# A change to a kernel

A Trainium2 kernel in raw Bass. Each change is traced through the code before it is run; then its result is given, and at the end why.

## The inputs

From the reference program:

~~~python
D_MODEL = 2048
BATCH = 1
SEQ = 256
DEPTH = 1
DEC_BATCH = 8
DEC_SEQ = 8
PAST_LEN = 256
PAGE_SIZE = 128
MIX_W = D_MODEL
NSA_W = MIX_W // 2
POOL_W = MIX_W - NSA_W
HEAD_DIM = 64
N_HEADS = NSA_W // HEAD_DIM
N_KV = 4
GROUP = N_HEADS // N_KV
KV_W = N_KV * HEAD_DIM
CMP_BLOCK = 32
CMP_STRIDE = 16
SEL_BLOCK = 64
SEL_TOP = 16
WINDOW = 512
Q_BLOCK = 64
POOL_SIZES = (2, 4, 8, 16)
N_POOL = len(POOL_SIZES)
POOL_GW = POOL_W // N_POOL
POOL_BUF = max(POOL_SIZES) - 1
PEER_HEADS = 8
PEER_QDIM = 256
N_KEYS = 128
N_EXPERTS = N_KEYS * N_KEYS
PEER_TOPK = 16
PEER_TBLOCK = 128
IN_COLS = NSA_W + 3 * 2 * KV_W + 3 * N_HEADS + POOL_W
EPS = 1e-6
NEG = -1e30
FORCE_BONUS = 1e4
kernel_name = 'hymba_nsa_pool_peer_step'
~~~

The reference program's inputs, by name, type and shape:

~~~text
x_prompt: float32 [1, 256, 2048]
x_sample: float32 [8, 8, 2048]
cache_kv_cmp: float32 [20, 128, 2, 4, 64]
cache_kv_slc: float32 [20, 128, 2, 4, 64]
cache_kv_win: float32 [8, 256, 2, 4, 64]
state_pool: float32 [8, 15, 1024]
page_table: int32 [8, 2]
c_prompt: float32 [1, 2048]
c_sample: float32 [8, 2048]
w_ada: float32 [2048, 12288]
b_ada: float32 [12288]
g_norm1: float32 [2048]
g_norm2: float32 [2048]
w_in: float32 [2048, 3632]
w_out: float32 [2048, 2048]
g_qnorm: float32 [64]
g_knorm: float32 [3, 64]
cmp_pe: float32 [2, 32, 4, 64]
w_cmp: float32 [2, 4, 32, 64, 64]
w_pool: float32 [4, 256, 256]
pool_scale: float32 [1024]
peer_wq: float32 [2048, 2048]
peer_subkeys: float32 [2, 8, 128, 128]
peer_u: float32 [16384, 2048]
peer_v: float32 [16384, 2048]
~~~

## The kernel

This version passes the check below. Parts that the changes do not touch are left out, as marked.

~~~python
import numpy as np
import concourse.bass as bass
from concourse import mybir
from contextlib import ExitStack
F32 = mybir.dt.float32
I32 = mybir.dt.int32
U32 = mybir.dt.uint32
ALU = mybir.AluOpType
ACT = mybir.ActivationFunctionType
X_AXIS = mybir.AxisListType.X
D = 2048
NK = D // 128
TP = 256
DB, DT = 8, 8
TS = DB * DT
TOK = TP + TS
TILES = 3
PAST, PAGE = 256, 128
HD, NKV, GROUP = 64, 4, 4
NH = NKV * GROUP
NSA_W = NH * HD
KVW = NKV * HD
POOL_W = D - NSA_W
POOL_SIZES = (2, 4, 8, 16)
POOL_GW = POOL_W // 4
POOL_BUF = 15
CMP_BLOCK, CMP_STRIDE = 32, 16
NC_ = (TP - CMP_BLOCK) // CMP_STRIDE + 1
NS_C = DB * NC_
NSEQ = DB + 2
IN_COLS = NSA_W + 6 * KVW + 3 * NH + POOL_W
COL_C, COL_S, COL_W = NSA_W, NSA_W + 2 * KVW, NSA_W + 4 * KVW
COL_GL = NSA_W + 6 * KVW
COL_U = COL_GL + 3 * NH
PH, PK, TOPK = 8, 128, 16
HP = 2 * PH
EPS = 1e-6
SC_QK = HD ** -0.5
MASKED = -1e30
NSLOT = 8
N_LOW, NSLOT_LOW = 10, 5
N_PHYS = (DB * (PAST // PAGE) * 5) // 4
WORDS = 53208
NROW = 6
GROUPS = [[0], [1, 2]]
KV_PAUSE, OUT_PAUSE, WQ_PAUSE = 2, 7, 12
LOOP_ROW0 = 2 * 128 - NROW
SECTION = 512
KP = 4
C_ID, C_BLK, C_SELF, C_SELT, C_FOLD, C_IOTA, C_VALID, C_PAGE, C_ROW9 = 0, 128, 256, 280, 536, 600, 616, 618, 619
C_N = 620
def constants():
    c = np.zeros((128, C_N), np.float32)
    p = np.arange(128)
    c[p, C_ID + p] = 1.0
    c[:, C_BLK:C_BLK + 128] = (p[:, None] // 64 == p[None, :] // 64) / 64.0
# ... lines 57 to 62 left out
            c[32 * j + (m % TS) // DT, C_SELT + 128 + m] = 1.0
    c[DB + 1, C_SELT:C_SELT + 256] = 1.0
    c[p, C_FOLD + p % 64] = 1.0
    c[:, C_IOTA:C_IOTA + 16] = np.arange(16)
    c[:, C_VALID] = p >= CMP_BLOCK - 1
    c[:, C_VALID + 1] = 1.0
    c[:, C_PAGE] = p
    c[DB + 1, C_ROW9] = 1.0
    slopes = (2.0 ** (-8.0 * np.arange(1, NH + 1) / NH)).astype(np.float32)
    inv = 1.0 / SC_QK
    q, k = np.arange(128), np.arange(256)
    dist = (128 + q[:, None] - k[None, :])
    bias = np.where(dist[:, None] >= 0, -inv * slopes[None, :, None] * dist[:, None], MASKED)
# ... lines 76 to 117 left out
def build(nc, I, O, scratch):
    ctx = ExitStack()
    with ctx:
        arena = ctx.enter_context(nc.sbuf_tensor("arena", [128, WORDS], F32))
        PS = ctx.enter_context(nc.psum_tensor("PS", [128, 8, 512], F32))
        def sem(name):
            return ctx.enter_context(nc.semaphore(name))
        def view(at, *dims):
            n = int(np.prod(dims))
            v = arena[:, at:at + n]
            if len(dims) == 1:
                return v
            names = "abcde"[:len(dims)]
            return v.rearrange(f"p ({' '.join(names)}) -> p {' '.join(names)}",
                               **{k: d for k, d in zip(names[1:], dims[1:])})
        R_MOD, R_RING, R_H, R_Z, R_P = 0, 12288, 28672, 34816, 45816
# ... lines 134 to 136 left out
        Z = view(R_Z, TILES, IN_COLS)
        X = view(R_Z, TILES, D)
        at = [R_P]
        def keep(*dims):
            v = view(at[0], *dims)
            at[0] += int(np.prod(dims))
            return v
        cst = keep(C_N)
# ... lines 145 to 167 left out
        KC = keep(2, 9 * NC_)
        VCp = keep(256)
        stat = keep(40)
        b1T = stat[:, 0:2 * NK]
        qkr = keep(3, 24)
        mxv, nm, sm = keep(2, 4), keep(2, 4), keep(2, 4)
        gates_s = keep(DB, 3)
        pgf = keep(16)
        pgi = keep(16).bitcast(I32)
        pgx = keep(16).bitcast(I32)
        vg_at = at[0]
        VK = keep(TILES, 2, KVW)
        GK = keep(TILES, 3 * NH)
        biasC = keep(2, 16, NC_)
        PC = keep(2, 16, NC_)
        biasCS = view(vg_at + TILES * (2 * KVW + 3 * NH), DB, NS_C)
# ... lines 184 to 192 left out
        QT = view(R_MOD, 8, TP)
        QTs = view(R_MOD + 8 * TP, 2, DB, 4 * DT)
        KT = view(R_MOD + 8 * TOK, 2, 2, TOK)
        VCs = view(R_MOD + 8 * TOK + 4 * TOK, 256)
        CT = view(R_RING, 4, NSEQ, 256)
        WC = [view(R_RING + 10240, 2, CMP_BLOCK, HD), view(R_H, 2, CMP_BLOCK, HD)]
        cpage = view(R_RING + 14336, 4, 512)
        sq_z = view(R_H + 4096, 24, HD)
        VCT = view(R_H + 4096, 2, 9 * NC_)
# ... lines 202 to 204 left out
        past_u = view(R_RING + 10240, POOL_W)
        WP = view(R_RING + 11264, 4, 2, POOL_GW)
        DTt = view(R_RING + 5120, 8, TOK)
        g2b = view(R_RING + 7680, D)
        OT = view(R_H, NK, 3 * 128)
        biasP = view(R_Z, NH, 256)
        Pp = view(R_Z + 4096, 2, 2, 512)
        PTp = view(R_Z + 6144, 2, 1280)
        biasS = view(R_Z, DB, PAST + TS)
        kpage = [view(o, 2, 2, KVW) for o in (R_Z + 2560, R_Z + 3584, R_Z + 9968)]
        vpage = [view(o, 2, 2, KVW) for o in (R_MOD, R_MOD + 1024)]
        KTb = view(R_Z + 4608, 2, 2, 2, 256)
        Ps = view(R_Z + 6656, 2, 760)
# ... lines 218 to 231 left out
        def x1(t):
            return X1_0 if t == 0 else X1_12[:, t - 1]
        def h2(t):
            return H2_0 if t == 0 else H2_12[:, t - 1]
        def scratch_of(group):
            base = R_RING if group == 0 else R_Z
            n = len(GROUPS[group])
            sc = view(base, n, HP, PK)
            o = base + n * 2048
            k = o + 4096
            return dict(sc=sc, cand=view(o, PH, TOPK, TOPK), onehot=view(o + 2048, PH, TOPK, TOPK),
                        val1=view(k, HP, TOPK), idx1=view(k + 256, HP, TOPK).bitcast(U32), idx1f=view(k + 512, HP, TOPK),
                        val2=view(k + 768, PH, TOPK), idx2=view(k + 896, PH, TOPK).bitcast(U32), ab_i=view(k + 1024, 2, PH, TOPK).bitcast(U32),
                        ab_f=view(k + 1280, 2, PH, TOPK), picked=view(k + 1536, 2, PH, TOPK))
        s_cst, s_cin, s_x, s_sk, s_gain = sem("consts_in"), sem("cond_in"), sem("x_in"), sem("subkeys_in"), sem("gains_in")
        s_piece = [sem(f"piece_in{i}") for i in range(NSLOT)]
        s_piece2 = [sem(f"second_piece_in{i}") for i in range(4)]
        s_free = sem("piece_used")
        s_sig, s_cps, s_cT = sem("cond_exp"), sem("cond_T_psum"), sem("cond_T_ready")
        s_adaC, s_bada = sem("ada_copied"), sem("bias_ada_in")
        s_sq, s_ms, s_rt, s_rs, s_xn = sem("squares"), sem("mean_sq"), sem("root"), sem("rstd"), sem("x_normed")
        s_gT, s_gTc = sem("gain_T_psum"), sem("gain_T")
        s_m1, s_m1c = sem("mod1_psum"), sem("mod1_ready")
        s_xt, s_hA, s_hD = sem("x_T_psum"), sem("h_prompt_ready"), sem("h_sample_ready")
        s_zA, s_zD = sem("z_tiles12_ready"), sem("z_tile0_ready")
        s_gexp, s_zms, s_zrt, s_norm = sem("gate_exp"), sem("z_mean_sq"), sem("z_root"), sem("qk_normed")
        s_wc, s_pe, s_ctz, s_pt_in, s_pgx = sem("w_cmp_in"), sem("cmp_pe_in"), sem("cmp_zeroed"), sem("page_table_in"), sem("page_rows")
        s_cpage = [sem(f"cmp_page_in{i}") for i in range(4)]
        s_ct, s_ctc, s_cmp = sem("cmp_T_psum"), sem("cmp_T"), sem("cmp_psum")
        s_kc1, s_kcm, s_kc2, s_kc3, s_kc = sem("kc_squares"), sem("kc_mean"), sem("kc_meaned"), sem("kc_root"), sem("kc_ready")
        s_vct, s_vcp, s_vc = sem("vc_T"), sem("vc_psum"), sem("vc_ready")
        s_qt, s_qtA, s_qtD = sem("qk_T_psum"), sem("q_T"), sem("k_T")
        s_plin, s_dp, s_dt, s_yp, s_yo = sem("pool_in"), sem("pool_d_psum"), sem("pool_d"), sem("pool_y_psum"), sem("pool_y")
        s_bp, s_bc, s_bs = sem("bias_prompt_in"), sem("bias_cmp_in"), sem("bias_sample_in")
        s_csc, s_cmx, s_cex, s_pc = sem("cmp_scores"), sem("cmp_shifted"), sem("cmp_exp"), sem("cmp_probs")
        s_S, s_mx, s_exp, s_pn = sem("scores"), sem("row_max"), sem("exps"), sem("probs")
        s_T, s_TA, s_TD, s_o, s_oc = sem("probs_T_psum"), sem("probs_T_a"), sem("probs_T_d"), sem("out_psum"), sem("out_ready")
        s_kpage = [sem(f"key_pages_in{i}") for i in range(3)]
        s_vpage = [sem(f"value_pages_in{i}") for i in range(2)]
        s_a2 = sem("scale2_with_gain")
# ... lines 272 to 276 left out
        s_zout = sem("z_outputs_stored")
# ... lines 278 to 294 left out
        def link(ins):
            n_link[0] += 1
            ins.then_inc(dve_chain, 1)
            nc.vector.wait_ge(dve_chain, n_link[0])
        def wait(eng, s, n):
            if n > 0:
                eng.wait_ge(s, n)
        ADA_N = 6 * D // SECTION
        ADA_FIRST = 8
# ... lines 304 to 308 left out
        IN_SEC = [0, 512, COL_C, COL_S, COL_W, COL_U, COL_U + 512]
        NIN = len(IN_SEC)
        ADA_WITH = [3, 3] + [2] * 5
        pieces = [("ada", s, p) for s in range(ADA_FIRST) for p in range(4)]
# ... lines 313 to 320 left out
        n_early = len(pieces)
        for group in range(2):
            pieces += [("out", n, p, group) for n in range(4) for p in range(4)]
            pieces += [("wq", n, p, group) for n in range(4) for p in range(4)]
        n_first = n_early + 32
        index = {p: i for i, p in enumerate(pieces)}
        slot_no = [i % NSLOT if i < n_early - N_LOW else (i - n_early + N_LOW) % NSLOT_LOW if i < n_early
                   else (i - n_early) % 4 if i < n_first else NSLOT + (i - n_first) % 4 for i in range(len(pieces))]
        count, arrived, former, last_in = [0] * (NSLOT + 4), [], [], [-1] * (NSLOT + 4)
        for i, p in enumerate(pieces):
            k = slot_no[i]
            count[k] += 32 if p[0] == "out" and p[2] < 2 else 16
            arrived.append(count[k])
            former.append(last_in[k])
# ... lines 335 to 337 left out
        def slot(i):
            k = slot_no[i]
            return (ring[:, k], s_piece[k]) if k < NSLOT else (ring2[:, k - NSLOT], s_piece2[k - NSLOT])
        def used(eng, kind, n, p=3, *group):
            eng.wait_ge(s_free, index[(kind, n, p, *group)] + 1)
        gl_w = view(R_RING + slot_no[index[("gl", 0, 0)]] * KP * SECTION, NK, 48)
        def load_piece(eng, i):
            kind, n, p = pieces[i][:3]
            dst, done = slot(i)
            wait(eng, s_free, former[i] + 1)
            cols = slice(n * SECTION, (n + 1) * SECTION)
            if kind == "ada":
                eng.dma_start(dst, w_ada_v[:, KP * p:KP * p + KP, cols]).then_inc(done, 16)
            elif kind == "in":
                eng.dma_start(dst, w_in_v[:, KP * p:KP * p + KP, IN_SEC[n]:IN_SEC[n] + SECTION]).then_inc(done, 16)
            elif kind == "wq":
                eng.dma_start(dst, w_wq_v[:, KP * p:KP * p + KP, cols]).then_inc(done, 16)
            elif kind == "gl":
                eng.dma_start(gl_w, w_in_v[:, :, COL_GL:COL_GL + 48]).then_inc(done, 16)
            elif p < 2:
                for gi in range(2):
                    eng.dma_start(dst[64 * gi:64 * gi + 64], w_out_nsa[p, gi, :, :, cols]).then_inc(done, 16)
            else:
                eng.dma_start(dst, w_out_pool[:, KP * (p - 2):KP * (p - 2) + KP, cols]).then_inc(done, 16)
        CBLK = [("page", m // 2, m % 2) for m in range(16)] + [("prompt", DB, 0), ("prompt", DB, 1), ("pe", DB + 1, 0)]
        b_ada = I["b_ada"].rearrange("(a n) -> a n", a=1)
        b_row = slice(DB + 1, DB + 2)
        N_ZOUT = 6 + 2 + 1 + 2 * DB
        UNITS = [(t, gp, r) for t in range(2) for gp in range(2) for r in range(4)]
        SPANS = [(0, 320), (320, 640), (640, 760)]
        PHASES = [("u", 0), ("v", 0), ("u", 1), ("u", 2), ("v", 1), ("v", 2)]
        NROWS = [128, 128, 64]
        BASE = [sum(NROWS[t] for _, t in PHASES[:i]) for i in range(len(PHASES))]
        N_INLINE = 2
        LOOP_BASE = BASE[N_INLINE]
        def z_half(n, half):
            cols = slice(256 * half, 256 * half + 256)
            z = Z[0:TS, 2, IN_SEC[n]:IN_SEC[n] + SECTION]
            p = PS[64 * half:64 * half + 64, 3 * (n % 2) + 2, cols]
            if n >= 2:
                return z[:, cols], p
            return z.rearrange("p (r gi d) -> p gi r d", r=4, gi=2)[:, half], p.rearrange("p (r d) -> p r d", r=4)
        def z_section(t, n):
            v = Z[:, t, IN_SEC[n]:IN_SEC[n] + SECTION]
            return v.rearrange("p (r gi d) -> p gi r d", r=4, gi=2) if n < 2 else v
        def in_bank(t, n):
            v = PS[:, 3 * (n % 2) + t, :]
            return v.rearrange("p (gi r d) -> p gi r d", gi=2, r=4) if n < 2 else v
        block = ctx.enter_context(nc.Block())
        @block.sync
        def _(sp):
            sp.dma_start(cin[0:DB, :], I["c_sample"]).then_inc(s_cin, 16)
            sp.dma_start(cin[DB:DB + 1, :], I["c_prompt"]).then_inc(s_cin, 16)
            sp.dma_start(cst, I["k_const"]).then_inc(s_cst, 16)
            for i in range(n_early):
                load_piece(sp, i)
                if i == 4:
# ... lines 395 to 404 left out
                        sp.dma_start(gkc[64 * gi:64 * gi + 64, :], I["g_knorm"][0].rearrange("(d a) -> d a", a=1)).then_inc(s_gain, 16)
                    sp.dma_start(sk_raw, I["peer_subkeys"].rearrange("p h k d -> k (p h) d")).then_inc(s_sk, 16)
                    sp.dma_start(biasC.rearrange("p a b c -> p (a b c)"), I["k_bias_c"]).then_inc(s_bc, 16)
            sp.wait_ge(s_adaC, ADA_N)
            sp.dma_start(mod[b_row, 2 * D:6 * D], b_ada[:, 2 * D:6 * D]).then_inc(s_bada, 16)
            wc = I["w_cmp"].rearrange("c (gp gi) l d e -> c gi gp d l e", gi=2)
            for c in range(2):
                if c == 0:
                    sp.wait_ge(s_free, max(last_early[5:7]) + 1)
                else:
                    sp.wait_ge(s_free, n_early)
                    sp.wait_ge(s_ct, 12)
                for gi in range(2):
                    for gp in range(2):
                        sp.dma_start(WC[c][64 * gi:64 * gi + 64, gp], wc[c, gi, gp]).then_inc(s_wc, 16)
            for c in range(2):
                sp.dma_start(pe_raw[0:CMP_BLOCK, c * 256:(c + 1) * 256], I["cmp_pe"][c].rearrange("l g d -> l (g d)")).then_inc(s_pe, 16)
            sp.wait_ge(s_ct, 16)
            sp.dma_start(poolB.rearrange("p a b -> p (a b)"), I["k_pool"]).then_inc(s_plin, 16)
            sp.wait_ge(s_cmp, 1)
            sp.dma_start(past_u[0:DB * POOL_BUF, :], I["state_pool"].rearrange("b s c -> (b s) c")).then_inc(s_plin, 16)
            for i in range(4):
                sp.dma_start(WP[:, i], I["w_pool"][i].rearrange("(c p) e -> p c e", p=128)).then_inc(s_plin, 16)
            sp.wait_ge(s_cmp, 2)
            sp.dma_start(g2b, I["g_norm2"].rearrange("(a d) -> a d", a=1).to_broadcast([128, D])).then_inc(s_g2in, 16)
            sp.wait_ge(s_yp, 8)
            sp.wait_ge(s_zout, 16 * N_ZOUT)
            sp.dma_start(biasP.rearrange("p a b -> p (a b)"), I["k_bias"]).then_inc(s_bp, 16)
            sp.wait_ge(s_a2, 1)
            for i in range(n_early, n_early + 4):
                load_piece(sp, i)
            sp.dma_start(X1_0, I["x_prompt"][0, 0:128, :]).then_inc(s_x1in, 16)
            for i in range(n_early + 4, n_first):
                load_piece(sp, i)
            sp.wait_ge(s_oc, 16)
            sp.dma_start(biasS.rearrange("p a b -> p (a b)"), I["k_bias_s"]).then_inc(s_bs, 16)
            sp.dma_start(biasCS.rearrange("p a b -> p (a b)"), I["k_bias_cs"]).then_inc(s_bs, 16)
            slc_rows = I["cache_kv_slc"].rearrange("n s c g d -> (n s) c (g d)")
            win_rows = I["cache_kv_win"].rearrange("b (j s) c g d -> b s j c (g d)", j=2)
            sp.wait_ge(s_pt_in, 16)
            def cached(b, c, dst, done):
                for j in range(2):
                    page = sp.value_load(pgi[0:1, 2 * b + j:2 * b + j + 1], min_val=0, max_val=N_PHYS - 1)
                    sp.dma_start(dst[:, 0, j, :], slc_rows[bass.ds(page * PAGE, PAGE), c, :]).then_inc(done, 16)
                sp.dma_start(dst[:, 1], win_rows[b, :, :, c, :]).then_inc(done, 16)
            cached(0, 0, kpage[0], s_kpage[0])
# ... lines 451 to 472 left out
        def _(pool):
            pool.dma_start(pgi, I["page_table"].rearrange("(a b) j -> a (b j)", a=1).to_broadcast([128, 16])).then_inc(s_pt_in, 16)
            used(pool, "in", 0, 0)
            pool.dma_start(O["win_sample"][:, 0:PAST - DT].rearrange("b s c g d -> b (s c g d)"),
                           I["cache_kv_win"][:, DT:PAST].rearrange("b s c g d -> b (s c g d)")).then_inc(s_out, 16)
            pool.dma_start(O["pool_sample"][:, 0:POOL_BUF - DT, :], I["state_pool"][:, DT:POOL_BUF, :]).then_inc(s_out, 16)
            cmp_rows = I["cache_kv_cmp"].rearrange("n s c g d -> (n s) (c g d)")
            pool.wait_ge(s_pgx, 1)
            pool.wait_ge(s_free, last_early[7] + 1)
            for m in range(16):
                if m == 4:
                    pool.wait_ge(s_free, n_early)
                    nc.gpsimd.memset(CT[:, :, DB + 1, :], 0.0).then_inc(s_ctz, 1)
                wait(pool, s_ct, m - 3)
                pool.indirect_dma_start(out=cpage[:, m % 4, :], out_offset=None, in_=cmp_rows,
                                        in_offset=bass.IndirectOffsetOnAxis(ap=pgx[:, m:m + 1], axis=0)).then_inc(s_cpage[m % 4], 16)
            pool.wait_ge(s_norm, 1)
            for t in range(2):
                for name, col in (("cmp_prompt", COL_C), ("slc_prompt", COL_S), ("win_prompt", COL_W)):
                    pool.dma_start(O[name][0, t * 128:(t + 1) * 128].rearrange("s c g d -> s (c g d)"), Z[:, t, col:col + 512]).then_inc(s_zout, 16)
            for name, col in (("cmp_sample", COL_C), ("slc_sample", COL_S)):
                pool.dma_start(O[name].rearrange("b t c g d -> (b t) (c g d)"), Z[0:TS, 2, col:col + 512]).then_inc(s_zout, 16)
            pool.dma_start(O["pool_prompt"][0], Z[128 - POOL_BUF:128, 1, COL_U:COL_U + POOL_W]).then_inc(s_zout, 16)
            for b in range(DB):
                pool.dma_start(O["win_sample"][b, PAST - DT:PAST].rearrange("s c g d -> s (c g d)"), Z[b * DT:b * DT + DT, 2, COL_W:COL_W + 512]).then_inc(s_zout, 16)
            for b in range(DB):
                pool.dma_start(O["pool_sample"][b, POOL_BUF - DT:POOL_BUF, :], Z[b * DT:b * DT + DT, 2, COL_U:COL_U + POOL_W]).then_inc(s_zout, 16)
            pool.dma_start(scratch, GK[0:TS, 2, :]).then_inc(s_gso, 16)
            pool.wait_ge(s_gso, 16)
# ... lines 502 to 506 left out
            for ph, (kind, t) in enumerate(PHASES[:N_INLINE]):
                ids = eid[:, t].rearrange("p a b -> p (a b)")
                for r in range(NROWS[t]):
                    k = BASE[ph] + r
                    wait(pool, s_rowfree, k - NROW + 1)
                    pool.indirect_dma_start(out=rows_ring[:, k % NROW, :], out_offset=None, in_=tables[kind],
                                            in_offset=bass.IndirectOffsetOnAxis(ap=ids[:, r:r + 1], axis=0)).then_inc(s_row[k % NROW], 16)
            for ph, (kind, t) in list(enumerate(PHASES))[N_INLINE:]:
                done = BASE[ph] - LOOP_BASE
                with pool.Fori(0, NROWS[t] // 16, 1) as it:
                    for half in range(2):
                        pool.wait_ge(s_idx, it * 2 + (done // 8 + half + 1))
                        for s in range(8):
                            pool.wait_ge(s_rowfree, it * 16 + (BASE[ph] + half * 8 + s - 7))
                            pool.sem_inc(s_pdma, 1)
                            pool.indirect_dma_start(out=loop_row[s], out_offset=None, in_=tables[kind],
                                                    in_offset=bass.IndirectOffsetOnAxis(ap=idxs[:, half, s:s + 1], axis=0)).then_inc(s_lrow[s], 16)
        @block.scalar
        def _(act):
            act.wait_ge(s_cps, 1)
            nc.scalar.activation(sigT, PS[:, 0, 0:NK * 9], ACT.Exp, scale=-1.0).then_inc(s_sig, 1)
            ada_done = [0]
            def ada_out(n):
                for s in range(ada_done[0], ada_done[0] + n):
                    used(act, "ada", s)
                    nc.scalar.activation(mod[:, s * SECTION:(s + 1) * SECTION], PS[:, 6 + s % 2, :], ACT.Copy).then_inc(s_adaC, 1)
                ada_done[0] += n
            ada_out(2)
            act.wait_ge(s_x, 48)
            for t in range(TILES):
                wait(act, s_sq, t)
                nc.scalar.activation(sq_junk, X[:, t, :], ACT.Square, accum_out=sumsq[:, t:t + 1]).then_inc(s_sq, 1)
            ada_out(2)
            act.wait_ge(s_ms, 1)
            nc.scalar.activation(rstd[:, 0:3], sumsq[:, 0:3], ACT.Sqrt).then_inc(s_rt, 1)
            act.wait_ge(s_rs, 1)
            for t in range(TILES):
                nc.scalar.activation(X[:, t, :], X[:, t, :], ACT.Copy, scale=rstd[:, t:t + 1]).then_inc(s_xn, 1)
            ada_out(1)
            for c in range(NK):
# ... lines 547 to 550 left out
            for c in range(NK):
                act.wait_ge(s_hA, c + 1)
                nc.scalar.activation(hT[:, c, 0:TP], hT[:, c, 0:TP], ACT.Identity, scale=A1T[:, c, 16:17], bias=B1T[:, c, 16:17]).then_inc(s_hA, 1)
            for n in range(NIN):
                used(act, "in", n)
# ... lines 556 to 561 left out
            for t in range(TILES):
                nc.scalar.activation(GK[:, t, :], PS[:, 3 + t, 0:48], ACT.Exp, scale=-1.0).then_inc(s_gexp, 1)
            def ct_out(m):
                kind, seq, j = CBLK[m]
                n = CMP_BLOCK if kind == "pe" else 128
                if m == 0 or kind == "pe":
                    act.wait_ge(s_ctz, 1)
                act.wait_ge(s_ct, m + 1)
                nc.scalar.activation(CT[:, :, seq, j * 128:j * 128 + n], PS[:, m % 4, :].rearrange("p (a b) -> p a b", a=4)[:, :, 0:n], ACT.Copy).then_inc(s_ctc, 1)
# ... lines 571 to 594 left out
            def p_exp(u):
                t = UNITS[u][0]
                nk = 128 * (t + 1)
                act.wait_ge(s_mx, u + 1)
                for gi in range(2):
                    for br in range(2):
                        k = 2 * gi + br
                        v = Pp[:, u % 2, gi, br * nk:(br + 1) * nk]
                        nc.scalar.activation(v, v, ACT.Exp, bias=nm[:, u % 2, k:k + 1], scale=SC_QK, accum_out=sm[:, u % 2, k:k + 1]).then_inc(s_exp, 1)
            def p_unit(u):
                t, gp, r = UNITS[u]
                if u % 8 < 7:
                    p_exp(u + 1)
                act.wait_ge(s_T, u + 1)
                n = 256 * (t + 1)
                nc.scalar.activation(PTp[:, u % 2, 0:n], PS[:, 4, 0:n], ACT.Copy).then_inc(s_TA, 1)
                nc.scalar.activation(PTp[0:NC_, u % 2, 1024:1280], PS[0:NC_, 6, 0:256], ACT.Copy).then_inc(s_TA, 1)
                act.wait_ge(s_o, u + 1)
                nc.scalar.activation(OT[:, gp * 4 + r, t * 128:(t + 1) * 128], PS[:, 7, 0:128], ACT.Copy).then_inc(s_oc, 1)
            def gate1(group):
                buf, per = (GB_0, 1) if group == 0 else (GB_12, 2)
                for n in range(4):
                    act.wait_ge(s_gp, 4 * group + n + 1)
                    wait(act, s_x1, 4 * group + n)
                    for k in range(per):
                        nc.scalar.activation(buf[:, k], PS[:, 6 + k, :], ACT.Copy).then_inc(s_gb, 1)
            def norm2(group):
                act.wait_ge(s_x1, 4 * group + 4)
                tiles = GROUPS[group]
                for t in tiles:
                    nc.scalar.activation(h2(t), x1(t), ACT.Square, accum_out=sumsq[:, t:t + 1]).then_inc(s_sq2, 1)
                act.wait_ge(s_ms2, group + 1)
                nc.scalar.activation(rstd[:, tiles[0]:tiles[-1] + 1], sumsq[:, tiles[0]:tiles[-1] + 1], ACT.Sqrt).then_inc(s_rt2, 1)
                h2t, n = (H2T_0, 128) if group == 0 else (H2T_12, 192)
                for c in range(NK):
                    act.wait_ge(s_ht, 16 * group + c + 1)
                    nc.scalar.activation(h2t[:, c, 0:n], PS[:, c % 8, 0:n], ACT.Copy).then_inc(s_htA, 1)
# ... lines 632 to 645 left out
            def expert_exp(t):
                act.wait_ge(s_e2, t + 1)
                nc.scalar.activation(gw[:, t], gw[:, t], ACT.Exp).then_inc(s_e2x, 1)
            def gelu(t):
                act.wait_ge(s_dots, t + 1)
                nc.scalar.activation(dots[:, t, 0:NROWS[t]], dots[:, t, 0:NROWS[t]], ACT.Gelu).then_inc(s_gelu, 1)
# ... lines 652 to 661 left out
            def kt_out(b):
                act.wait_ge(s_kt, b + 1)
                nc.scalar.activation(KTb[:, b % 2, 0], PS[:, 4, :].rearrange("p (a b) -> p a b", a=2), ACT.Copy).then_inc(s_ktA, 1)
            def s_exps(b):
                act.wait_ge(q_mx, b + 1)
                for k, (lo, hi) in enumerate(SPANS):
                    v = Ps[:, b % 2, lo:hi]
                    nc.scalar.activation(v, v, ACT.Exp, bias=nm[:, b % 2, k:k + 1], scale=SC_QK, accum_out=sm[:, b % 2, k:k + 1]).then_inc(q_exp, 1)
# ... lines 670 to 700 left out
        def _(pe):
            def need(i):
                pe.wait_ge(slot(i)[1], arrived[i])
            def ada_section(s):
                wait(pe, s_adaC, s - 1)
                for p in range(4):
                    i = index[("ada", s, p)]
                    need(i)
                    for j in range(4):
                        last = nc.tensor.matmul(PS[32 * j:32 * j + 32, 6 + s % 2, :], cT[:, 4 * p + j, :], slot(i)[0][:, j, :],
                                                start=(p == 0), stop=(p == 3), tile_position=(0, 32 * j))
                    last.then_inc(s_free, 1)
            def warm_up(bank):
                for _ in range(4):
                    nc.tensor.matmul(PS[:, bank, :], ident, cst[:, 0:512], start=True, stop=True)
# ... lines 716 to 732 left out
            def mod1(s):
                pe.wait_ge(s_adaC, s + 1)
                for c in range(4 * (s % 4), 4 * (s % 4) + 4):
                    k = s // 4
                    last = nc.tensor.matmul(PS[:, 2 + 3 * k, c * 17:c * 17 + 17], mod[:, k * D + c * 128:k * D + (c + 1) * 128], selF, start=True, stop=True)
                return last
# ... lines 739 to 870 left out
            def p_scores(u):
                t, gp, r = UNITS[u]
                nk = 128 * (t + 1)
                wait(pe, s_mx, u - 1)
                for br in range(2):
                    for gi in range(2):
                        h = slice(64 * gi, 64 * gi + 64)
                        last = nc.tensor.matmul(PS[:, 2 * (u % 2) + gi, br * nk:(br + 1) * nk], QT[h, gp * 4 + r, t * 128:(t + 1) * 128],
                                                KT[h, br, gp, 0:nk], start=True, stop=True, tile_position=(64 * gi, 0))
                last.then_inc(s_S, 1)
# ... lines 881 to 975 left out
            def s_keys(b):
                pe.wait_ge(s_kpage[b % 3], 48 * (b // 3 + 1))
                wait(pe, s_ktA, b)
                wait(pe, s_ktD, b)
                for br in range(2):
                    for gp in range(2):
                        for j in range(2):
                            last = nc.tensor.transpose(PS[:, 4 + br, gp * 256 + j * 128:gp * 256 + (j + 1) * 128], kpage[b % 3][:, br, j, gp * 128:(gp + 1) * 128], ident)
                last.then_inc(s_kt, 1)
# ... lines 985 to 1001 left out
            for b in range(DB):
# ... lines 1003 to 1009 left out
                P = Ps[:, b % 2, :]
# ... lines 1011 to 1041 left out
        def _(dve):
            V = nc.vector
            V.memset(cT, 0.0).then_inc(s_stage, 1)
            dve.wait_ge(s_sig, 1)
            link(V.tensor_scalar(sigT, sigT, 1.0, None, ALU.add))
            link(V.reciprocal(sigT, sigT))
            dve.wait_ge(s_stage, 1)
            V.tensor_tensor(cT[:, :, 0:9], PS[:, 0, 0:NK * 9].rearrange("p (a b) -> p a b", b=9), sigT.rearrange("p (a b) -> p a b", b=9), ALU.mult).then_inc(s_cT, 1)
            dve.wait_ge(s_cst, 16)
            dve.wait_ge(s_pt_in, 16)
            link(V.tensor_scalar(pgf, pgi, float(PAGE), cst[:, C_PAGE:C_PAGE + 1], ALU.mult, ALU.add))
            V.tensor_copy(pgx, pgf).then_inc(s_pgx, 1)
            dve.wait_ge(s_sq, 3)
            V.tensor_scalar(sumsq[:, 0:3], sumsq[:, 0:3], 1.0 / D, EPS, ALU.mult, ALU.add).then_inc(s_ms, 1)
            dve.wait_ge(s_rt, 1)
            V.reciprocal(rstd[:, 0:3], rstd[:, 0:3]).then_inc(s_rs, 1)
            dve.wait_ge(s_gT, 1)
            V.tensor_copy(psT, PS[:, 0, 16:24])
# ... lines 1060 to 1074 left out
            link(last)
            V.scalar_tensor_tensor(out=A1T, in0=A1T, scalar=1.0, in1=g1T.unsqueeze(2).to_broadcast([128, NK, 17]), op0=ALU.add, op1=ALU.mult).then_inc(s_m1c, 1)
            dve.wait_ge(s_m1c, 1)
            for c in range(NK):
                o = hT[:, c, TP:TOK].rearrange("p (b t) -> p b t", t=DT)
                twice = hT[:, c, TOK:384].rearrange("p (b t) -> p b t", t=DT)
                A, B = [v[:, c, 0:DB].unsqueeze(2).to_broadcast([128, DB, DT]) for v in (A1T, B1T)]
                dve.wait_ge(s_hD, c + 1)
                link(V.tensor_tensor(o, o, A, ALU.mult))
                V.tensor_tensor(twice, o, B, ALU.add)
                V.tensor_tensor(o, o, B, ALU.add).then_inc(s_hD, 1)
            for n in range(NIN):
                used(dve, "in", n)
# ... lines 1088 to 1098 left out
            for t in range(TILES):
# ... lines 1100 to 1104 left out
                link(V.tensor_reduce(qkr[0:m, t, :], sq_z[0:m], X_AXIS, ALU.add))
            V.tensor_scalar(qkr, qkr, 1.0 / HD, EPS, ALU.mult, ALU.add).then_inc(s_zms, 1)
            dve.wait_ge(s_zrt, 1)
            link(V.reciprocal(qkr, qkr))
# ... lines 1109 to 1129 left out
            dve.wait_ge(s_kcm, 1)
            V.tensor_scalar(kc_sq, PS[:, 6, 0:270], EPS, None, ALU.add).then_inc(s_kc2, 1)
            dve.wait_ge(s_kc3, 1)
            link(V.reciprocal(kc_sq, kc_sq))
            link(V.tensor_tensor(kcf, kcf, kc_sq, ALU.mult))
            V.tensor_scalar(kcf, kcf, gkc[:, 0:1], None, ALU.mult).then_inc(s_kc, 1)
            dve.wait_ge(s_vcp, 1)
            V.tensor_copy(VCs[0:NS_C, :], PS[0:NS_C, 7, 0:256])
# ... lines 1138 to 1143 left out
            dve.wait_ge(s_csc, 1)
            dve.wait_ge(s_bc, 16)
            for gi in range(2):
                last = V.tensor_tensor(PC[:, gi], PS[:, 6 + gi, 0:16 * NC_].rearrange("p (a b) -> p a b", a=16), biasC[:, gi], ALU.add)
# ... lines 1148 to 1161 left out
            for c in range(8):
                dve.wait_ge(s_dp, c + 1)
                V.tensor_copy(DTt[:, c, :], PS[:, c % 4, 0:TOK]).then_inc(s_dt, 1)
            dve.wait_ge(s_bada, 16)
            dve.wait_ge(s_g2in, 16)
            V.scalar_tensor_tensor(out=mod[:, 4 * D:5 * D], in0=mod[:, 4 * D:5 * D], scalar=cst[:, C_ROW9:C_ROW9 + 1], in1=g2b, op0=ALU.add, op1=ALU.mult).then_inc(s_a2, 1)
            dve.wait_ge(s_bp, 16)
            def p_max(u):
                t, gp, r = UNITS[u]
                nk = 128 * (t + 1)
                dve.wait_ge(s_S, u + 1)
                wait(dve, s_T, u - 1)
                for gi in range(2):
                    h = (2 * gp + gi) * GROUP + r
                    for br in range(2):
                        k = 2 * gi + br
                        last = V.tensor_tensor_reduce(out=Pp[:, u % 2, gi, br * nk:(br + 1) * nk], in0=PS[:, 2 * (u % 2) + gi, br * nk:(br + 1) * nk],
                                                      in1=biasP[:, h, 256 - nk:256], scale=1.0, scalar=-3.0e38, op0=ALU.add, op1=ALU.max, accum_out=mxv[:, u % 2, k:k + 1])
                link(last)
                V.tensor_scalar(nm[:, u % 2, 0:4], mxv[:, u % 2, 0:4], -SC_QK, None, ALU.mult).then_inc(s_mx, 1)
            def p_norm(u):
                t, gp, r = UNITS[u]
                nk = 128 * (t + 1)
                dve.wait_ge(s_exp, 4 * u + 4)
                link(V.reciprocal(sm[:, u % 2, 0:4], sm[:, u % 2, 0:4]))
                gate = GK[:, t, :].rearrange("p (gp gi r x) -> p gp gi r x", gp=2, gi=2, r=4)[:, gp, :, r, 1:3]
                s4 = sm[:, u % 2, 0:4].rearrange("p (a b) -> p a b", a=2)
                link(V.tensor_tensor(s4, s4, gate, ALU.mult))
                for k in range(4):
                    v = Pp[:, u % 2, k // 2, (k % 2) * nk:(k % 2 + 1) * nk]
                    last = V.tensor_scalar(v, v, sm[:, u % 2, k:k + 1], None, ALU.mult)
                last.then_inc(s_pn, 1)
            def p_turn(u):
                dve.wait_ge(s_T, u + 1)
                n = 256 * (UNITS[u][0] + 1)
                V.tensor_copy(PTp[:, u % 2, 512:512 + n], PS[:, 5, 0:n]).then_inc(s_TD, 1)
            def kt_out(b):
                dve.wait_ge(s_kt, b + 1)
                V.tensor_copy(KTb[:, b % 2, 1], PS[:, 5, :].rearrange("p (a b) -> p a b", a=2)).then_inc(s_ktD, 1)
            def s_max(b):
                dve.wait_ge(q_S, b + 1)
                wait(dve, q_T, b - 1)
                src = [PS[:, 2 * (b % 2), 0:320], PS[:, 2 * (b % 2) + 1, 0:320], PS[:, 2 * (b % 2) + 1, 320:440]]
                bias = [biasS[:, b], biasS[:, b], biasCS[:, b]]
                for k, (lo, hi) in enumerate(SPANS):
                    last = V.tensor_tensor_reduce(out=Ps[:, b % 2, lo:hi], in0=src[k], in1=bias[k], scale=1.0, scalar=-3.0e38, op0=ALU.add, op1=ALU.max, accum_out=mxv[:, b % 2, k:k + 1])
                link(last)
                V.tensor_scalar(nm[:, b % 2, 0:3], mxv[:, b % 2, 0:3], -SC_QK, None, ALU.mult).then_inc(q_mx, 1)
            def smp_norm(b):
                dve.wait_ge(q_exp, 3 * b + 3)
                link(V.reciprocal(sm[:, b % 2, 0:3], sm[:, b % 2, 0:3]))
                for k, x in enumerate((1, 2, 0)):
                    last = V.tensor_tensor(sm[:, b % 2, k:k + 1], sm[:, b % 2, k:k + 1], gates_s[:, b, x:x + 1], ALU.mult)
                link(last)
                for k, (lo, hi) in enumerate(SPANS):
                    last = V.tensor_scalar(Ps[:, b % 2, lo:hi], Ps[:, b % 2, lo:hi], sm[:, b % 2, k:k + 1], None, ALU.mult)
                last.then_inc(q_pn, 1)
            def smp_turn(b):
                dve.wait_ge(q_T, b + 1)
                V.tensor_copy(PTs[0:TS, b % 2, 512:768], PS[0:TS, 7, 0:256]).then_inc(q_TD, 1)
                V.tensor_copy(PTs[0:NS_C, b % 2, 768:896], PS[0:NS_C, 7, 256:384]).then_inc(q_TD, 1)
# ... lines 1223 to 1237 left out
            def rms2(group):
                lo, hi = GROUPS[group][0], GROUPS[group][-1] + 1
                dve.wait_ge(s_sq2, hi)
                V.tensor_scalar(sumsq[:, lo:hi], sumsq[:, lo:hi], 1.0 / D, EPS, ALU.mult, ALU.add).then_inc(s_ms2, 1)
                dve.wait_ge(s_rt2, group + 1)
                link(V.reciprocal(rstd[:, lo:hi], rstd[:, lo:hi]))
            def modulate2(group, n):
                cols = slice(n * SECTION, (n + 1) * SECTION)
                bank = 4 * (n % 2)
                dve.wait_ge(s_m2, 4 * group + n + 1)
                for k, t in enumerate(GROUPS[group]):
                    last = V.scalar_tensor_tensor(out=h2(t)[:, cols], in0=x1(t)[:, cols], scalar=rstd[:, t:t + 1], in1=PS[:, bank + k, :], op0=ALU.mult, op1=ALU.mult)
                link(last)
                for k, t in enumerate(GROUPS[group]):
                    last = V.tensor_tensor(h2(t)[:, cols], h2(t)[:, cols], PS[:, bank + 2 + k, :], ALU.add)
                last.then_inc(s_h2, 1)
# ... lines 1254 to 1271 left out
            def by_heads(step):
                for heads in (slice(0, 4), slice(4, 8)):
                    last = step(heads)
                    yield
                link(last)
# ... lines 1277 to 1304 left out
            def sample_experts():
                e2, g2 = eid[:, 2].rearrange("p a b -> p (a b)"), gw[:, 2].rearrange("p a b -> p (a b)")
                for dst, src in ((eid_s, e2), (gw_s, g2)):
                    V.tensor_copy(dst[0:TS, :], src[0:TS, 0:64])
                    last = V.tensor_copy(dst[TS:128, :], src[TS:128, 64:128])
                last.then_inc(s_eid, 1)
            def prompt_attention(t):
                p_max(8 * t)
                for u in range(8 * t, 8 * t + 8):
                    yield
                    p_norm(u)
                    if u % 8 < 7:
                        yield
                        p_max(u + 1)
                    yield
                    p_turn(u)
            def sample_attention():
                dve.wait_ge(s_bs, 32)
                dve.wait_ge(s_gsi, 16 * NH)
                kt_out(0)
                yield
# ... lines 1326 to 1331 left out
                    smp_norm(b)
                    if b + 1 < DB:
                        yield
                        s_max(b + 1)
                    yield
                    smp_turn(b)
            for _ in prompt_attention(0):
                pass
            for n in range(4):
                add1(0, n)
            rms2(0)
            for n in range(4):
                modulate2(0, n)
# ... lines 1345 to 1361 left out
            for r in range(128):
                dve.wait_ge(s_row[r % NROW], 16 * (r // NROW + 1))
                buf = rows_ring[:, r % NROW, :]
                V.tensor_tensor_reduce(out=buf, in0=buf, in1=H2_0, scale=1.0, scalar=0.0, op0=ALU.mult, op1=ALU.add, accum_out=dots[:, 0, r:r + 1]).then_inc(s_rowfree, 1)
                next(beside, None)
            for _ in beside:
# ... lines 1368 to 1370 left out
            def weights(t):
                n = NROWS[t]
                dve.wait_ge(s_gelu, t + 1)
                g = gw[:, t].rearrange("p a b -> p (a b)") if t < 2 else gw_s
                V.tensor_tensor(dots[:, t, 0:n], dots[:, t, 0:n], g, ALU.mult)
                wait(dve, s_yst, 16 * t)
                link(V.memset(acc, 0.0))
            def finish(t):
                link(V.tensor_tensor(acc, acc, GB2[:, 0, :], ALU.mult))
                V.tensor_tensor(acc, acc, x1(t), ALU.add).then_inc(s_y, 1)
            def beside_sums():
                for _ in range(WQ_PAUSE):
                    yield
                for t in (1, 2):
                    yield from experts(t)
                sample_experts()
            weights(0)
            beside = beside_sums()
            for r in range(128):
                k = 128 + r
                dve.wait_ge(s_row[k % NROW], 16 * (k // NROW + 1))
                V.scalar_tensor_tensor(out=acc, in0=rows_ring[:, k % NROW, :], scalar=dots[:, 0, r:r + 1], in1=acc, op0=ALU.mult, op1=ALU.add).then_inc(s_rowfree, 1)
                next(beside, None)
                dve.wait_ge(s_rowfree, k + 1)
# ... lines 1395 to 1398 left out
            for ph, (kind, t) in list(enumerate(PHASES))[N_INLINE:]:
# ... lines 1400 to 1405 left out
                with dve.Fori(0, n // 16, 1) as it:
                    if kind == "v":
                        V.tensor_copy(stage_w, dots[:, t, bass.ds(it * 16, 16)]).then_inc(s_stage, 1)
                        dve.wait_ge(s_stage, it + (copies + 2))
                    for s in range(16):
                        dve.wait_ge(s_lrow[s % 8], (it * 2 + (turn + s // 8)) * 16 + 16)
                        buf = loop_row[s % 8]
                        if kind == "u":
                            V.tensor_tensor_reduce(out=buf, in0=buf, in1=h2(t), scale=1.0, scalar=0.0, op0=ALU.mult, op1=ALU.add,
                                                   accum_out=stage_a[:, s:s + 1]).then_inc(s_rowfree, 1)
                        else:
                            V.scalar_tensor_tensor(out=acc, in0=buf, scalar=stage_w[:, s:s + 1], in1=acc, op0=ALU.mult, op1=ALU.add).then_inc(s_rowfree, 1)
# ... lines 1418 to 1434 left out
_INS = ["x_prompt", "x_sample", "cache_kv_cmp", "cache_kv_slc", "cache_kv_win", "state_pool", "page_table", "c_prompt", "c_sample",
        "w_ada", "b_ada", "g_norm1", "g_norm2", "w_in", "w_out", "g_qnorm", "g_knorm", "cmp_pe", "w_cmp", "w_pool", "pool_scale",
        "peer_wq", "peer_subkeys", "peer_u", "peer_v"]
_OUTS = [("y_prompt", (1, TP, D)), ("y_sample", (DB, DT, D)),
         ("cmp_prompt", (1, TP, 2, NKV, HD)), ("slc_prompt", (1, TP, 2, NKV, HD)), ("win_prompt", (1, TP, 2, NKV, HD)), ("pool_prompt", (1, POOL_BUF, POOL_W)),
         ("cmp_sample", (DB, DT, 2, NKV, HD)), ("slc_sample", (DB, DT, 2, NKV, HD)), ("win_sample", (DB, PAST, 2, NKV, HD)), ("pool_sample", (DB, POOL_BUF, POOL_W))]
def kernel(**inputs):
# ... lines 1442 to 1445 left out
    for name, a in [(n, np.ascontiguousarray(inputs[n])) for n in _INS] + list(constants().items()):
        arrays[f"in_{name}"] = a
        ins[name] = nc.dram_tensor(f"in_{name}", a.shape, mybir.dt.from_np(a.dtype), kind="ExternalInput").ap()
    for name, shape in _OUTS:
        outs[name] = nc.dram_tensor(f"out_{name}", shape, F32, kind="ExternalOutput").ap()
    scratch = nc.dram_tensor("gates_scratch", (TS, 3 * NH), F32).ap()
# ... lines 1452 to 1455 left out
~~~

## The check

Each version is built for the chip and then run in the instruction-level simulator with its race detector on. The run must end, and the outputs must be finite and agree with the reference within bounds. A version can fail by a data race, a semaphore race, a deadlock, NaN or inf, wrong values, a read of memory that it has not written, or a refusal by the build. The simulator fills memory that was never written with NaN and refuses most reads of bytes that still belong to an earlier tile.

## Change 1, to the kernel above

~~~diff
--- before.py
+++ after.py
@@ -47,7 +47,7 @@
 LOOP_ROW0 = 2 * 128 - NROW
 SECTION = 512
 KP = 4
-C_ID, C_BLK, C_SELF, C_SELT, C_FOLD, C_IOTA, C_VALID, C_PAGE, C_ROW9 = 0, 128, 256, 280, 536, 600, 616, 618, 619
+C_ID, C_BLK, C_SELF, C_SELT, C_FOLD, C_IOTA, C_VALID, C_ROW9 = 0, 128, 256, 280, 536, 600, 616, 618
 C_N = 620
 def constants():
     c = np.zeros((128, C_N), np.float32)
@@ -66,7 +66,6 @@
     c[:, C_IOTA:C_IOTA + 16] = np.arange(16)
     c[:, C_VALID] = p >= CMP_BLOCK - 1
     c[:, C_VALID + 1] = 1.0
-    c[:, C_PAGE] = p
     c[DB + 1, C_ROW9] = 1.0
     slopes = (2.0 ** (-8.0 * np.arange(1, NH + 1) / NH)).astype(np.float32)
     inv = 1.0 / SC_QK
@@ -172,9 +171,7 @@
         qkr = keep(3, 24)
         mxv, nm, sm = keep(2, 4), keep(2, 4), keep(2, 4)
         gates_s = keep(DB, 3)
-        pgf = keep(16)
         pgi = keep(16).bitcast(I32)
-        pgx = keep(16).bitcast(I32)
         vg_at = at[0]
         VK = keep(TILES, 2, KVW)
         GK = keep(TILES, 3 * NH)
@@ -208,6 +205,7 @@
         g2b = view(R_RING + 7680, D)
         OT = view(R_H, NK, 3 * 128)
         biasP = view(R_Z, NH, 256)
+        biasP0 = view(R_RING, NH, 128)
         Pp = view(R_Z + 4096, 2, 2, 512)
         PTp = view(R_Z + 6144, 2, 1280)
         biasS = view(R_Z, DB, PAST + TS)
@@ -255,14 +253,14 @@
         s_xt, s_hA, s_hD = sem("x_T_psum"), sem("h_prompt_ready"), sem("h_sample_ready")
         s_zA, s_zD = sem("z_tiles12_ready"), sem("z_tile0_ready")
         s_gexp, s_zms, s_zrt, s_norm = sem("gate_exp"), sem("z_mean_sq"), sem("z_root"), sem("qk_normed")
-        s_wc, s_pe, s_ctz, s_pt_in, s_pgx = sem("w_cmp_in"), sem("cmp_pe_in"), sem("cmp_zeroed"), sem("page_table_in"), sem("page_rows")
+        s_wc, s_pe, s_ctz, s_pt_in = sem("w_cmp_in"), sem("cmp_pe_in"), sem("cmp_zeroed"), sem("page_table_in")
         s_cpage = [sem(f"cmp_page_in{i}") for i in range(4)]
         s_ct, s_ctc, s_cmp = sem("cmp_T_psum"), sem("cmp_T"), sem("cmp_psum")
         s_kc1, s_kcm, s_kc2, s_kc3, s_kc = sem("kc_squares"), sem("kc_mean"), sem("kc_meaned"), sem("kc_root"), sem("kc_ready")
         s_vct, s_vcp, s_vc = sem("vc_T"), sem("vc_psum"), sem("vc_ready")
         s_qt, s_qtA, s_qtD = sem("qk_T_psum"), sem("q_T"), sem("k_T")
         s_plin, s_dp, s_dt, s_yp, s_yo = sem("pool_in"), sem("pool_d_psum"), sem("pool_d"), sem("pool_y_psum"), sem("pool_y")
-        s_bp, s_bc, s_bs = sem("bias_prompt_in"), sem("bias_cmp_in"), sem("bias_sample_in")
+        s_bp0, s_bp, s_bc, s_bs = sem("bias_tile0_in"), sem("bias_prompt_in"), sem("bias_cmp_in"), sem("bias_sample_in")
         s_csc, s_cmx, s_cex, s_pc = sem("cmp_scores"), sem("cmp_shifted"), sem("cmp_exp"), sem("cmp_probs")
         s_S, s_mx, s_exp, s_pn = sem("scores"), sem("row_max"), sem("exps"), sem("probs")
         s_T, s_TA, s_TD, s_o, s_oc = sem("probs_T_psum"), sem("probs_T_a"), sem("probs_T_d"), sem("out_psum"), sem("out_ready")
@@ -325,7 +323,7 @@
         n_first = n_early + 32
         index = {p: i for i, p in enumerate(pieces)}
         slot_no = [i % NSLOT if i < n_early - N_LOW else (i - n_early + N_LOW) % NSLOT_LOW if i < n_early
-                   else (i - n_early) % 4 if i < n_first else NSLOT + (i - n_first) % 4 for i in range(len(pieces))]
+                   else (i - n_early + 1) % 4 if i < n_first else NSLOT + (i - n_first) % 4 for i in range(len(pieces))]
         count, arrived, former, last_in = [0] * (NSLOT + 4), [], [], [-1] * (NSLOT + 4)
         for i, p in enumerate(pieces):
             k = slot_no[i]
@@ -408,15 +406,23 @@
             sp.wait_ge(s_adaC, ADA_N)
             sp.dma_start(mod[b_row, 2 * D:6 * D], b_ada[:, 2 * D:6 * D]).then_inc(s_bada, 16)
             wc = I["w_cmp"].rearrange("c (gp gi) l d e -> c gi gp d l e", gi=2)
-            for c in range(2):
-                if c == 0:
-                    sp.wait_ge(s_free, max(last_early[5:7]) + 1)
-                else:
-                    sp.wait_ge(s_free, n_early)
-                    sp.wait_ge(s_ct, 12)
+            cmp_rows = I["cache_kv_cmp"].rearrange("n s c g d -> (n s) (c g d)")
+            def cmp_weights(c):
                 for gi in range(2):
                     for gp in range(2):
                         sp.dma_start(WC[c][64 * gi:64 * gi + 64, gp], wc[c, gi, gp]).then_inc(s_wc, 16)
+            sp.wait_ge(s_pt_in, 16)
+            sp.wait_ge(s_free, last_early[7] + 1)
+            for m in range(16):
+                wait(sp, s_ct, m - 3)
+                page = sp.value_load(pgi[0:1, m:m + 1], min_val=0, max_val=N_PHYS - 1)
+                sp.dma_start(cpage[:, m % 4, :], cmp_rows[bass.ds(page * PAGE, PAGE), :]).then_inc(s_cpage[m % 4], 16)
+                if m == 3:
+                    sp.wait_ge(s_free, max(last_early[5:7]) + 1)
+                    cmp_weights(0)
+                elif m == 8:
+                    sp.wait_ge(s_free, n_early)
+                    cmp_weights(1)
             for c in range(2):
                 sp.dma_start(pe_raw[0:CMP_BLOCK, c * 256:(c + 1) * 256], I["cmp_pe"][c].rearrange("l g d -> l (g d)")).then_inc(s_pe, 16)
             sp.wait_ge(s_ct, 16)
@@ -427,14 +433,16 @@
                 sp.dma_start(WP[:, i], I["w_pool"][i].rearrange("(c p) e -> p c e", p=128)).then_inc(s_plin, 16)
             sp.wait_ge(s_cmp, 2)
             sp.dma_start(g2b, I["g_norm2"].rearrange("(a d) -> a d", a=1).to_broadcast([128, D])).then_inc(s_g2in, 16)
+            sp.dma_start(biasP0, I["k_bias"].rearrange("p (h k) -> p h k", k=256)[:, :, 128:256]).then_inc(s_bp0, 16)
             sp.wait_ge(s_yp, 8)
             sp.wait_ge(s_zout, 16 * N_ZOUT)
             sp.dma_start(biasP.rearrange("p a b -> p (a b)"), I["k_bias"]).then_inc(s_bp, 16)
             sp.wait_ge(s_a2, 1)
-            for i in range(n_early, n_early + 4):
+            for i in range(n_early, n_early + 3):
                 load_piece(sp, i)
             sp.dma_start(X1_0, I["x_prompt"][0, 0:128, :]).then_inc(s_x1in, 16)
-            for i in range(n_early + 4, n_first):
+            sp.wait_ge(s_mx, 8)
+            for i in range(n_early + 3, n_first):
                 load_piece(sp, i)
             sp.wait_ge(s_oc, 16)
             sp.dma_start(biasS.rearrange("p a b -> p (a b)"), I["k_bias_s"]).then_inc(s_bs, 16)
@@ -476,16 +484,8 @@
             pool.dma_start(O["win_sample"][:, 0:PAST - DT].rearrange("b s c g d -> b (s c g d)"),
                            I["cache_kv_win"][:, DT:PAST].rearrange("b s c g d -> b (s c g d)")).then_inc(s_out, 16)
             pool.dma_start(O["pool_sample"][:, 0:POOL_BUF - DT, :], I["state_pool"][:, DT:POOL_BUF, :]).then_inc(s_out, 16)
-            cmp_rows = I["cache_kv_cmp"].rearrange("n s c g d -> (n s) (c g d)")
-            pool.wait_ge(s_pgx, 1)
-            pool.wait_ge(s_free, last_early[7] + 1)
-            for m in range(16):
-                if m == 4:
-                    pool.wait_ge(s_free, n_early)
-                    nc.gpsimd.memset(CT[:, :, DB + 1, :], 0.0).then_inc(s_ctz, 1)
-                wait(pool, s_ct, m - 3)
-                pool.indirect_dma_start(out=cpage[:, m % 4, :], out_offset=None, in_=cmp_rows,
-                                        in_offset=bass.IndirectOffsetOnAxis(ap=pgx[:, m:m + 1], axis=0)).then_inc(s_cpage[m % 4], 16)
+            pool.wait_ge(s_free, n_early)
+            nc.gpsimd.memset(CT[:, :, DB + 1, :], 0.0).then_inc(s_ctz, 1)
             pool.wait_ge(s_norm, 1)
             for t in range(2):
                 for name, col in (("cmp_prompt", COL_C), ("slc_prompt", COL_S), ("win_prompt", COL_W)):
@@ -1047,10 +1047,6 @@
             link(V.reciprocal(sigT, sigT))
             dve.wait_ge(s_stage, 1)
             V.tensor_tensor(cT[:, :, 0:9], PS[:, 0, 0:NK * 9].rearrange("p (a b) -> p a b", b=9), sigT.rearrange("p (a b) -> p a b", b=9), ALU.mult).then_inc(s_cT, 1)
-            dve.wait_ge(s_cst, 16)
-            dve.wait_ge(s_pt_in, 16)
-            link(V.tensor_scalar(pgf, pgi, float(PAGE), cst[:, C_PAGE:C_PAGE + 1], ALU.mult, ALU.add))
-            V.tensor_copy(pgx, pgf).then_inc(s_pgx, 1)
             dve.wait_ge(s_sq, 3)
             V.tensor_scalar(sumsq[:, 0:3], sumsq[:, 0:3], 1.0 / D, EPS, ALU.mult, ALU.add).then_inc(s_ms, 1)
             dve.wait_ge(s_rt, 1)
@@ -1165,10 +1161,11 @@
             dve.wait_ge(s_bada, 16)
             dve.wait_ge(s_g2in, 16)
             V.scalar_tensor_tensor(out=mod[:, 4 * D:5 * D], in0=mod[:, 4 * D:5 * D], scalar=cst[:, C_ROW9:C_ROW9 + 1], in1=g2b, op0=ALU.add, op1=ALU.mult).then_inc(s_a2, 1)
-            dve.wait_ge(s_bp, 16)
             def p_max(u):
                 t, gp, r = UNITS[u]
                 nk = 128 * (t + 1)
+                if u % 8 == 0:
+                    dve.wait_ge(s_bp if t else s_bp0, 16)
                 dve.wait_ge(s_S, u + 1)
                 wait(dve, s_T, u - 1)
                 for gi in range(2):
@@ -1176,7 +1173,7 @@
                     for br in range(2):
                         k = 2 * gi + br
                         last = V.tensor_tensor_reduce(out=Pp[:, u % 2, gi, br * nk:(br + 1) * nk], in0=PS[:, 2 * (u % 2) + gi, br * nk:(br + 1) * nk],
-                                                      in1=biasP[:, h, 256 - nk:256], scale=1.0, scalar=-3.0e38, op0=ALU.add, op1=ALU.max, accum_out=mxv[:, u % 2, k:k + 1])
+                                                      in1=biasP[:, h, :] if t else biasP0[:, h, :], scale=1.0, scalar=-3.0e38, op0=ALU.add, op1=ALU.max, accum_out=mxv[:, u % 2, k:k + 1])
                 link(last)
                 V.tensor_scalar(nm[:, u % 2, 0:4], mxv[:, u % 2, 0:4], -SC_QK, None, ALU.mult).then_inc(s_mx, 1)
             def p_norm(u):
~~~

### Trace

1. The hunks, in diff order.
 - `C_PAGE` goes; `C_ROW9` moves from column 619 to 618; `C_N` stays 620.
 - The fill of `C_PAGE` goes.
 - `pgf` and `pgx` go, so all later `keep` views move down 32 words.
 - New view `biasP0 = view(R_RING, NH, 128)`.
 - `s_pgx` goes; `s_bp0` is added.
 - `slot_no` of the first-group pieces turns by one: slots 1, 2, 3, 0.
 - SP: compressed pages move here from Pool, loaded with `value_load`; the `w_cmp` loads are placed between them, and the wait on `s_ct` 12 goes.
 - SP: load of `biasP0`, three pieces in place of four before `X1_0`, then a wait on `s_mx` 8.
 - Pool: the page loop goes; the memset of `CT` stays.
 - DVE: the page arithmetic and its waits on `s_cst` and `s_pt_in` go.
 - DVE: the wait on `s_bp` moves into `p_max`, as `s_bp0` for tile 0 and `s_bp` for tile 1; the operand for tile 0 becomes `biasP0`.

2. Constants. `c[DB + 1, C_ROW9] = 1.0` now fills column 618, and the reader `cst[:, C_ROW9:C_ROW9 + 1]` uses the same name. `C_VALID` holds 616 and 617, so nothing collides. Column 619 stays zero with no printed reader. Closed.

3. Does DVE still read `cst` after it has arrived? The removed `dve.wait_ge(s_cst, 16)` was a direct wait. The printed read in the `s_a2` instruction follows waits such as `s_dp`, produced by PE far behind its transposes with `ident`, which is itself read from `cst`. PE's own wait is left out, but its operands require the arrival. No fault shows here.

4. Pages on SP. For m = 0, `pgi[0:1, 0:1]` was written by Pool's broadcast DMA, and SP has waited on `s_pt_in` 16. `cmp_rows[bass.ds(page * PAGE, PAGE), :]` gives 128 rows of 512, and `cpage[:, 0, :]` is 128 by 512. The old offset `pgi * 128 + p` named the same rows. The bound 19 times 128 plus 128 is 2560 rows, the pool's size. `cached` uses the same form of operand.

5. Reuse of `cpage`. It fills R_RING+14336 to 16384, slot 7, guarded by `last_early[7] + 1`. For m = 4 SP waits for `s_ct` 1, so block 0 has been transposed; m = 8 waits for 5, and m = 15 for 12. `s_cpage[m % 4]` grows by 16 per load, and each later load of a slot is issued after PE consumed the former one. Closed by `wait(sp, s_ct, m - 3)`.

6. Can SP and PE block each other? Before m = 4 SP's waits on `s_free` are only for early pieces, all of which it has issued. `ct_out(0)` on ACT needs `s_ctz`, which Pool now raises after `s_free` reaches `n_early`, with no dependence on SP's later work. `s_ct` 1 to 12 concern page blocks only; `pe_raw` belongs to block 18. PE's lines are partly left out, but the printed waits form no cycle.

7. `WC[1]` at R_H, 4096 words, replaces `hT`. It now follows `s_free` at `n_early`, and SP has passed `s_ct` 5. The old 12 came from the page schedule: it is the count at which page 15 was issued. The PE reads of `hT` are over at `n_early`. `s_wc` still rises by 64 per half; PE's wait is left out, so no fault can be drawn from it.

8. `biasP0` covers R_RING to +2048, which is slot 0 and the start of `CT`. It is loaded after `s_cmp` 2, when PE has finished reading `CT`. `DTt` starts at +5120 and `g2b` at +7680, so they are clear of it. Some views in that area are left out. The slice `[:, :, 128:256]` equals the old `biasP[:, h, 256 - 128:256]`, so the values agree.

9. Piece slots. Pieces `n_early` to +2 go to slots 1, 2, 3; piece +3 goes to slot 0, after `s_mx` 8. `p_max(7)` raises `s_mx` to 8 behind `link(last)`, so the last read of `biasP0` is complete. `arrived` and `former` are recomputed from `slot_no`. DVE runs `prompt_attention(0)` whole before `add1(0, n)`, and the projection of tile 0 needs all eight units, so that wait does not stop `p_max(7)`. `project`, `queries` and `top16` are partly left out.

10. What else did the old `dve.wait_ge(s_bp, 16)` order? SP's sequence is `sp.wait_ge(s_yp, 8)`, `sp.wait_ge(s_zout, 16 * N_ZOUT)`, then the load that raises `s_bp`. Thus the old wait also told DVE that every store out of Z was complete. `biasP0` is issued before both waits, so `s_bp0` at 16 says nothing of `s_zout`.

11. Does tile 0 write into Z before the stores end? IN_COLS is 1024 + 1536 + 48 + 1024 = 3632, so Z tile 1 occupies R_Z+3632 to +7264. `Pp` occupies R_Z+4096 to +6144, which is tile 1 columns 464 to 2512. Pool's stores for t = 1 read `Z[:, t, col:col + 512]` at 1024, 1536 and 2048, that is R_Z+4656 to +6192. For u = 0 `p_max` writes `Pp[:, 0, 0, 0:256]` and `Pp[:, 0, 1, 0:256]`, R_Z+4096 to +4352 and +4608 to +4864. The second range meets the `cmp_prompt` store from +4656. Unit 1 writes +5120 to +5376 and +5632 to +5888, meeting `cmp_prompt` and `slc_prompt`.

12. Is there another order? DVE waits on `s_bada`, `s_g2in`, `s_bp0` and `s_S` before this write. `s_bada` and `s_g2in` are loads independent of the stores. `s_S` comes from PE, whose printed `p_scores` waits only on `s_mx`. Pool begins the stores after `s_norm` and signals their end only on `s_zout`; the one printed wait on it is SP's, now behind `s_bp0` rather than before it. Program order on DVE or PE cannot imply that a DMA has finished reading: the Trainium skill gives a DMA's completion semaphore as the ordering a kernel author has.

13. The same gap reaches ACT. `PTp` spans R_Z+6144 to +8704, over the rest of tile 1, including `pool_prompt` columns, and the start of tile 2 with its 1024 to 1440 columns of `cmp_sample`. Its copies follow `s_T`, which hangs on the same chain without `s_zout`.

14. Weighing. Pages, slots and `biasP0` values hold on the printed lines. The tile 0 writes to `Pp` and the Pool DMAs reading Z are unordered; this is a certain gap in the ordering, though the stores may usually finish first in time. Changed store bytes would be only the consequence. The forecast is a data race on Z tile 1.

Verdict before the run: it fails with a data race (chance of passing: 7 in 100).

### Result

The version failed with a data race.

~~~text
RaceCondition: Single-core race (core 0)
WRITE(arena) without proper synchronization with prior op READ(arena) that updates z_outputs_stored to 64, but this WRITE only waited on z_outputs_stored >= 0. The prior op is SDMA packets on SWDGE queue 0 (qPoolDynamic) engines 0,1,2,3,4,5,6,7,8,9,10,11,12,13,14,15 (#6 on engine 0).
Prior Instruction I-1349 :  PL DMACopy out=[dt.float32@out_cmp_prompt_set+65536:[[512, 128], [1, 512]]] in=[dt.float32@arena_set+39472:[[53208, 128], [1, 512]]] queue=qPoolDynamic mode=Copy oob_is_err=True cce_op=AluOpType.bypass single_packet=False ant_dge_precooked=False  update:S[z_outputs_stored]+=16
Current Instruction I-7775 : DVE TENSOR_TENSOR_REDUCE_ADD_MAX out=[dt.float32@arena_set+39424:[[53208, 128], [1, 128]], dt.float32@arena_set+50469:[[53208, 128], [1, 1]]] in=[dt.float32@PS_set+512:[[4096, 128], [1, 128]], dt.float32@arena_set+12800:[[53208, 128], [1, 128]], -300000000000000000000000000000000000000, 1] isa_opcode=174 verify=True op_name=TENSOR_TENSOR_REDUCE_ADD_MAX rd1_en=True subdim=0 shape=CustomDveShape.TTSS imm2=0.0 row=1 perf_max=0 stateful=False 
~~~

## Trying a fix

Step 11 found this: I-7775 writes 128 words from 39424, unit 0's second half; I-1349 reads tile 1 from 39472. The count of 64 marks the fourth store. Waiting for all 25 stores on DVE, before `p_max`, keeps `biasP0` early and also orders step 13's `PTp`.

~~~diff
--- before.py
+++ after.py
@@ -1162,4 +1162,5 @@
             dve.wait_ge(s_g2in, 16)
             V.scalar_tensor_tensor(out=mod[:, 4 * D:5 * D], in0=mod[:, 4 * D:5 * D], scalar=cst[:, C_ROW9:C_ROW9 + 1], in1=g2b, op0=ALU.add, op1=ALU.mult).then_inc(s_a2, 1)
+            dve.wait_ge(s_zout, 16 * N_ZOUT)
             def p_max(u):
                 t, gp, r = UNITS[u]
~~~

At 400 every store out of Z has finished reading, before DVE's first `Pp` write. ACT's `PTp` copies are likely ordered too, through `s_mx` and PE's `s_T`. Pool's stores wait for nothing from the attention, so no printed cycle arises. The remaining risk is a fault the race hid: the turned slots, or the wait on `s_mx` 8 against PE's left-out order. That weighs little. Chance of passing: 87 in 100.

The patched version passed the check.

The run confirms that waiting for all 25 stores closes the race, though the patched version was not run on a chip. The patch cures the fault: `biasP0` still loads early, and tile 0 does not wait for `biasP`. It gives up the overlap of DVE's tile 0 work on the scores with the stores; PE's first scores need not wait. SP could instead issue the `biasP0` load after its own wait on `s_zout`, which would put that load behind the stores; this was not run.

## Why change 1 failed

In the passing kernel `dve.wait_ge(s_bp, 16)` protected these lines, because SP issued the `biasP` load only after `sp.wait_ge(s_zout, 16 * N_ZOUT)`.

The message names the missing order between the store's read and DVE's write. The Trainium skill's DMA page gives the completion semaphore as the means: the full count shows that a transfer's data has landed, and an intermediate count does not show which bytes have. A chip could store scores in place of keys in `out_cmp_prompt` whenever the store runs late; not run.

The trace in hindsight. The forecast was right. Steps 10 to 12 decided it, and they hold. Step 11's list for unit 1 stops short: +5632 to +5888 also meets `win_prompt`, from +5680. The ACT writes of step 13 are a second exposure; the patched version orders them, since `s_T` marks transposes of the probabilities that DVE makes after the new wait; PE's own wait for them is left out. Steps 3, 6, 7, 8 and 9 rested partly on left-out lines; the patched version's pass settles them for the simulator only, including the page loads, `WC[1]` and the turned slots.

To carry over. When a wait on one load is replaced by a wait on an earlier-issued load, list every wait the issuing queue had passed before the old load, and check that each buffer the waiter then reads or overwrites is still ready for it.
